# A change to a kernel

A Trainium2 kernel in Tile. Each change is traced through the code before it is run; then its result is given, and at the end why.

## The inputs

From the reference program:

~~~python
D_MODEL = 1024
BATCH = 1
SEQ = 256
DEPTH = 1
D_MIX = D_MODEL
D_POOL = D_MIX // 2
D_ATTN = D_MIX - D_POOL
POOL_WINDOWS = (2, 4, 8, 16)
N_POOL_GROUPS = len(POOL_WINDOWS)
POOL_GROUP_DIM = D_POOL // N_POOL_GROUPS
HEAD_DIM = 64
N_HEADS = D_ATTN // HEAD_DIM
DILATION_PAIRS = ((128, 1), (512, 4), (2048, 16))
Q_BLOCK = 128
D_PROJ_IN = D_POOL + 3 * D_ATTN
D_FF = 2816
N_MOD = 9
EPS = 1e-6
kernel_name = "hybrid_pool_dilated_attn_macaron_block"
_drawn_inputs = setup_inputs
def setup_inputs(seed: int = 0) -> dict:
    key = jax.random.key(seed)
    ks = jax.random.split(key, 20)
    f32 = jnp.float32
    L, D = DEPTH, D_MODEL
    def nrm(k, shape, fan_in, mult=1.0):
        return jax.random.normal(k, shape, f32) * (mult * fan_in ** -0.5)
    def gain(k, shape):
        return 1.0 + 0.05 * jax.random.normal(k, shape, f32)
    return {
        "x": jax.random.normal(ks[0], (BATCH, SEQ, D), f32),
        "c": jax.random.normal(ks[1], (BATCH, D), f32),
        "w_ada": nrm(ks[2], (L, D, N_MOD * D), D, 0.5),
        "b_ada": 0.02 * jax.random.normal(ks[3], (L, N_MOD * D), f32),
        "g_ffn1": gain(ks[4], (L, D)),
        "w1_gate": nrm(ks[5], (L, D, D_FF), D),
        "w1_up": nrm(ks[6], (L, D, D_FF), D),
        "w1_down": nrm(ks[7], (L, D_FF, D), D_FF),
        "g_mix": gain(ks[8], (L, D)),
        "w_in": nrm(ks[9], (L, D, D_PROJ_IN), D),
        "w_pool": nrm(ks[10], (L, N_POOL_GROUPS, POOL_GROUP_DIM, POOL_GROUP_DIM), POOL_GROUP_DIM),
        "pool_scale": gain(ks[11], (L, D_POOL)),
        "w_out": nrm(ks[12], (L, D_MIX, D), D_MIX),
        "g_ffn2": gain(ks[13], (L, D)),
        "w2_gate": nrm(ks[14], (L, D, D_FF), D),
        "w2_up": nrm(ks[15], (L, D, D_FF), D),
        "w2_down": nrm(ks[16], (L, D_FF, D), D_FF),
        "g_final": gain(ks[17], (D,)),
    }
def setup_inputs(seed=0):
    import zlib
    import numpy as np
    out = dict(_drawn_inputs(seed))
    spreads = {}
    factors = {'b_ada': 2.884, 'g_ffn1': 7.643, 'g_mix': 5.079, 'pool_scale': 5.448, 'g_ffn2': 7.552}
    for name, (base, spread) in spreads.items():
        noise = np.random.default_rng([zlib.crc32(name.encode()), seed]).standard_normal(out[name].shape)
        drawn = base * np.exp(spread * noise) if base else spread * noise
        out[name] = jnp.asarray(drawn.astype(out[name].dtype))
    for name, factor in factors.items():
        out[name] = (out[name] * factor).astype(out[name].dtype)
    return out
~~~

## The kernel

This version passes the check below.

~~~python
from contextlib import ExitStack
import numpy as np
import concourse.bass as bass
import concourse.tile as tile
from concourse import mybir
from concourse.bass import ts
from concourse.masks import make_identity
from concourse._compat import with_exitstack
F32 = mybir.dt.float32
F32R = mybir.dt.float32r
AF = mybir.ActivationFunctionType
ALU = mybir.AluOpType
AX = mybir.AxisListType
P = 128
S = 256
NT = S // P
D = 1024
KD = D // P
DFF = 2816
NCH = DFF // 256
NMOD = 9
HEADS = 8
DH = 64
WINDOWS = (2, 4, 8, 16)
EPS = 1e-6
SH1, SC1, GT1, SH2, SC2, GT2, SH3, SC3, GT3 = range(NMOD)
LEAD = 4
HOLD = 3
AHEAD = 5
URGENT = 400
THIRD = 2
ADA = -100
RAW = 3
PARTS = 12
def plan():
    def pairs(m):
        return [("ada", (m * KD + 2 * i, m * KD + 2 * i + 1)) for i in range(KD // 2)]
    def both(sc, sh):
        return [("ada", (sc * KD + j, sh * KD + j)) for j in range(KD)]
    def ffn(f, first):
        units = []
        for ci in range(first, NCH):
            units += [("gu", (f, ci, 0)), ("gu", (f, ci, 1))]
            if 0 < ci < NCH - HOLD + 1:
                units.append(("down", (f, ci - 1)))
        return units + [("down", (f, ci)) for ci in range(NCH - HOLD, NCH)]
    def weave(main, extra, start, stop):
        out, done = [], 0
        for i, u in enumerate(main):
            out.append(u)
            upto = min(max(i + 1 - start, 0), stop - start) * len(extra) // (stop - start)
            out += extra[done:upto]
            done = max(done, upto)
        return out
    order = []
    lead, third = both(SC1, SH1), both(SC3, SH3)
    for j in range(KD):
        order += [lead[j], ("lead", (0, j))]
    f1 = ffn(0, LEAD)
    f1 = f1[:2] + [("down", (0, ci)) for ci in range(LEAD - 1)] + f1[2:]
    order += weave(f1, pairs(GT1) + both(SC2, SH2) + pairs(GT2) + third[:THIRD], 2, len(f1) - 4)
    mix = [("win", (ci, h)) for ci in (1, 2, 3, 0) for h in range(2)] + [("wout", i) for i in range(4)]
    order += weave(mix, third[THIRD:], 3, 10)
    f2 = ffn(1, 0)
    order += weave(f2, pairs(GT3), 8, len(f2) - 8)
    return order
def pack(inp):
    def f(name):
        return np.asarray(inp[name])
    adaT = f("w_ada")[0].T.reshape(NMOD * KD, P, D)
    gu, down = [], []
    for i in (1, 2):
        g = f(f"w{i}_gate")[0].reshape(KD, P, NCH, 256)
        u = f(f"w{i}_up")[0].reshape(KD, P, NCH, 256)
        gu.append(np.stack([g, u], axis=3))
        down.append(f(f"w{i}_down")[0].reshape(NCH, 2, P, D))
    win = f("w_in")[0].reshape(2, 4, P, 4, 512)
    wout = f("w_out")[0].reshape(4, 2, P, D)
    order = plan()
    w = np.empty((len(order), P, 2048), np.float32)
    for i, (kind, a) in enumerate(order):
        if kind == "ada":
            w[i].reshape(P, 2, D)[:] = adaT[list(a)].transpose(1, 0, 2)
        elif kind == "lead":
            w[i].reshape(P, LEAD, 2, 256)[:] = gu[a[0]][a[1], :, :LEAD]
        elif kind == "gu":
            w[i].reshape(P, 4, 2, 256)[:] = gu[a[0]][4 * a[2]:4 * a[2] + 4, :, a[1]].transpose(1, 0, 2, 3)
        elif kind == "down":
            w[i].reshape(P, 2, D)[:] = down[a[0]][a[1]].transpose(1, 0, 2)
        elif kind == "win":
            w[i].reshape(P, 4, 512)[:] = win[a[1], :, :, a[0]].transpose(1, 0, 2)
        else:
            w[i].reshape(P, 2, D)[:] = wout[a].transpose(1, 0, 2)
    vec = np.concatenate([
        f("b_ada")[0].reshape(NMOD * KD, P).T,
        f("g_ffn1")[0].reshape(KD, P).T,
        f("g_mix")[0].reshape(KD, P).T,
        f("g_ffn2")[0].reshape(KD, P).T,
        f("pool_scale")[0].reshape(4, P).T,
    ], axis=1)
    x = f("x")[0].reshape(NT, P, D).transpose(1, 0, 2).reshape(P, NT * D)
    wpool = f("w_pool")[0].transpose(1, 0, 2).reshape(P, 4 * P)
    return {
        "w": w, "vec": np.ascontiguousarray(vec), "x": np.ascontiguousarray(x),
        "c": np.ascontiguousarray(f("c")), "gf": np.ascontiguousarray(f("g_final")).reshape(1, D),
        "wpool": np.ascontiguousarray(wpool), "band": band(), "bias": bias_table(),
    }
def band():
    t = np.arange(S)
    out = np.zeros((P, 4, 2 * P + 16), np.float32)
    for g, win in enumerate(WINDOWS):
        cnt = np.minimum(t + 1, win).astype(np.float64)
        d = t[None, :] - t[:, None]
        b = np.where((d >= 0) & (d < win), 1.0 / cnt[None, :], 0.0) - (d == 0)
        out[:, g, :P + 16] = b[:P, :P + 16]
        out[:, g, P + 16:] = b[P:, P:]
    return out
def bias_table():
    d = P + np.arange(P)[:, None] - np.arange(S)[None, :]
    cnt = (d <= 128).astype(int) + (d % 4 == 0) + (d % 16 == 0)
    ok = (d >= 0) & (cnt > 0)
    out = np.empty((P, HEADS, S), np.float32)
    for h in range(HEADS):
        slope = 2.0 ** -(8.0 * (h + 1) / HEADS)
        out[:, h] = np.where(ok, np.log(np.maximum(cnt, 1)) - slope * d, -1e30)
    return out.reshape(P, HEADS * S)
@with_exitstack
def block_kernel(ctx, tc, w, vec, x, c, gf, wpool, bandd, biasd, out):
    nc = tc.nc
    order = plan()
    const = ctx.enter_context(tc.tile_pool(name="const", bufs=1))
    rawp = ctx.enter_context(tc.tile_pool(name="rawp", bufs=RAW))
    hip = ctx.enter_context(tc.tile_pool(name="hip", bufs=PARTS))
    lop = ctx.enter_context(tc.tile_pool(name="lop", bufs=PARTS))
    npool = ctx.enter_context(tc.tile_pool(name="npool", bufs=3))
    work = ctx.enter_context(tc.tile_pool(name="work", bufs=2))
    dram = ctx.enter_context(tc.tile_pool(name="dram", bufs=1, space=bass.MemoryType.DRAM))
    accp = ctx.enter_context(tc.tile_pool(name="accp", bufs=4, space=bass.MemoryType.PSUM))
    psp = ctx.enter_context(tc.tile_pool(name="psp", bufs=4, space=bass.MemoryType.PSUM))
    mm = nc.tensor.matmul
    urgent = lambda: tc.high_priority(offset=URGENT)
    ffn1_pool = tc.tile_pool(name="ffn1", bufs=1, reuse_waits="tile")
    fp = [ffn1_pool.__enter__()]
    h = const.tile([P, NT * D], F32, name="h")
    crow = work.tile([P, D], F32, name="crow", tag="gt", bufs=1)[0:1, :]
    vecs = const.tile([P, vec.shape[1]], F32, name="vecs")
    nc.sync.dma_start(h[:, 0:D], x[:, 0:D])
    nc.scalar.dma_start(crow, c)
    nc.sync.dma_start(h[:, D:2 * D], x[:, D:2 * D])
    nc.scalar.dma_start(vecs, vec)
    G1, GM, G2, PS = NMOD * KD, NMOD * KD + KD, NMOD * KD + 2 * KD, NMOD * KD + 3 * KD
    mod = const.tile([P, NMOD * KD], F32, name="mod")
    acol = const.tile([P, 3 * KD], F32, name="acol")
    ident = const.tile([P, P], F32, name="ident")
    make_identity(nc, ident)
    wide = const.tile([P, P], F32, name="wide")
    nc.vector.tensor_scalar(wide, ident, float(D) ** 0.5, None, ALU.mult)
    mhalf = const.tile([P, 1], F32, name="mhalf")
    nc.gpsimd.memset(mhalf, -0.5)
    ones = const.tile([1, P], F32, name="ones")
    nc.vector.memset(ones, 1.0)
    cb = const.tile([P, D], F32, name="cb")
    pos = [0]
    ready = {}
    done_mod = set()
    place = {u: i for i, u in enumerate(order)}
    def fetch():
        i = pos[0]
        pos[0] += 1
        kind, a = order[i]
        raw = rawp.tile([P, 2048], F32, name=f"raw{i}", tag="raw")
        nc.sync.dma_start(raw, w[i])
        if kind == "ada":
            with tc.high_priority(offset=ADA if i >= 2 * KD else 0):
              for s, m in enumerate(a):
                junk = work.tile([P, D], mybir.dt.bfloat16, name=f"junk{m}", tag="junk", bufs=1)
                nc.vector.tensor_tensor_reduce(
                    junk, raw[:, ts(s, D)], cb, 1.0, vecs[:, m:m + 1], ALU.mult, ALU.add, mod[:, m:m + 1])
                done_mod.add(m)
            return
        his, los = [], []
        for s in range(2):
            hi = hip.tile([P, 1024], F32R, name=f"hi{i}_{s}", tag="hi")
            lo = lop.tile([P, 1024], F32R, name=f"lo{i}_{s}", tag="lo")
            n = 1024 // (2 if i == 1 else 1)
            for o in range(0, 1024, n):
                src = raw[:, s * 1024 + o:s * 1024 + o + n]
                nc.scalar.copy(hi[:, o:o + n], src)
                nc.vector.tensor_tensor(lo[:, o:o + n], src, hi[:, o:o + n].bitcast(F32), ALU.subtract)
            his.append(hi)
            los.append(lo)
        ready[(kind, a)] = (his, los)
    def cols(halves, i):
        return halves[i // 2][:, ts(i % 2, 512)]
    def want(kind, a):
        i = place[(kind, a)]
        n = sum(1 for k, _ in order[i + 1:pos[0]] if k != "ada") if pos[0] > i else -1
        while pos[0] < len(order) and n < AHEAD:
            n += order[pos[0]][0] != "ada"
            fetch()
        return ready[(kind, a)]
    def split(hi_ap, lo_ap, src):
        nc.scalar.copy(hi_ap, src)
        nc.vector.tensor_tensor(lo_ap, src, hi_ap.bitcast(F32), ALU.subtract)
    def scaled_ident(t, tag):
        ss = work.tile([P, 2], F32, name=f"ss{tag}", tag="ss")
        for b in range(2):
            sq = work.tile([P, 512], F32, name=f"sq{tag}{b}", tag="t2", bufs=3)
            nc.scalar.activation(sq, h[:, t * D + b * 512:t * D + b * 512 + 512], AF.Square, accum_out=ss[:, b:b + 1])
        v = work.tile([P, 1], F32, name=f"v{tag}", tag="v")
        nc.vector.tensor_scalar(v, ss[:, 0:1], ss[:, 1:2], D * EPS, ALU.add, ALU.add)
        r = work.tile([P, 1], F32, name=f"r{tag}", tag="r")
        nc.gpsimd.tensor_tensor(r, v, mhalf, ALU.pow)
        return r
    def normed_t(t, r, b, tag):
        dg = work.tile([P, P], F32, name=f"dg{tag}{b}", tag="dg")
        if b == 0:
            nc.vector.tensor_scalar(dg, wide, r, None, ALU.mult)
            normed_t.dg = dg
        pt = psp.tile([P, 4, P], F32, name=f"xt{tag}{b}", tag="ps")
        for i in range(4):
            mm(pt[:, i, :], h[:, t * D + (4 * b + i) * P:t * D + (4 * b + i + 1) * P], normed_t.dg, start=True, stop=True)
        return pt
    def new_n(tag):
        return (npool.tile([P, KD, P], F32R, name=f"nh{tag}", tag="nh"),
                npool.tile([P, KD, P], F32R, name=f"nl{tag}", tag="nl"))
    def norm_mod(t, which, shm, tag):
        r = scaled_ident(t, tag)
        nh, nl = new_n(tag)
        for b in range(2):
            pt = normed_t(t, r, b, tag)
            n32 = work.tile([P, 4, P], F32, name=f"n32{tag}{b}", tag="t2", bufs=3)
            for i in range(4):
                j = 4 * b + i
                a, s = acol[:, which * KD + j:which * KD + j + 1], mod[:, shm * KD + j:shm * KD + j + 1]
                if i % 2:
                    nc.scalar.activation(n32[:, i, :], pt[:, i, :], AF.Identity, bias=s, scale=a)
                else:
                    nc.vector.tensor_scalar(n32[:, i, :], pt[:, i, :], a, s, ALU.mult, ALU.add)
            split(nh[:, 4 * b:4 * b + 4, :], nl[:, 4 * b:4 * b + 4, :], n32)
        return nh, nl
    def scale_cols(which, scm, goff, lo=0, hi=KD):
        assert all(m * KD + j in done_mod for j in range(lo, hi) for m in (scm, scm - 1))
        nc.vector.scalar_tensor_tensor(
            acol[:, which * KD + lo:which * KD + hi], mod[:, scm * KD + lo:scm * KD + hi], 1.0,
            vecs[:, goff + lo:goff + hi], ALU.add, ALU.mult)
    def gate_rows(gtm, factor):
        assert all(gtm * KD + j in done_mod for j in range(KD))
        pt = psp.tile([KD, P], F32, name=f"gp{gtm}", tag="ps")
        nc.tensor.transpose(pt, mod[:, ts(gtm, KD)], ident)
        sb = work.tile([KD, P], F32, name=f"gs{gtm}", tag="gs", bufs=1)
        nc.scalar.activation(sb, pt, AF.Copy, scale=factor)
        d = dram.tile([KD, P], F32, name=f"gd{gtm}", tag=f"gd{gtm}")
        nc.scalar.dma_start(d, sb)
        g = work.tile([P, D], F32, name=f"gt{gtm}", tag="gt", bufs=1)
        nc.scalar.dma_start(g, d.rearrange("(o a) b -> o (a b)", o=1).to_broadcast([P, D]))
        return g
    def residual(t, accs, g, tag):
        for b in range(2):
            tmp = work.tile([P, 512], F32, name=f"res{tag}{t}{b}", tag="t2", bufs=3)
            nc.vector.tensor_tensor(tmp, accs[b], g[:, ts(b, 512)], ALU.mult)
            hs = h[:, t * D + b * 512:t * D + b * 512 + 512]
            nc.vector.tensor_tensor(hs, hs, tmp, ALU.add)
    def gemm(ps, nh, nl, k, whi, wlo, first, last):
        mm(ps, nh[:, k, :], whi, start=first, stop=False)
        mm(ps, nl[:, k, :], whi, start=False, stop=False)
        mm(ps, nh[:, k, :], wlo, start=False, stop=last)
    def ffn_chunk(f, ci, n, t):
        ps = psp.tile([P, 512], F32, name=f"gu{f}_{ci}_{t}", tag="ps")
        for hf in range(2):
            hi, lo = want("gu", (f, ci, hf))
            for k in range(4):
                gemm(ps, n[t][0], n[t][1], 4 * hf + k, cols(hi, k), cols(lo, k),
                     hf == 0 and k == 0, hf == 1 and k == 3)
        return ps
    def swiglu(f, ci, t, ps, pr=None):
        with urgent():
            sg = fp[0].tile([P, 256], F32, name=f"sg{f}_{ci}_{t}", tag="sg", bufs=2)
            nc.scalar.activation(sg, ps[:, 0:256], AF.Silu)
            if pr is None:
                pr = fp[0].tile([P, 256], F32, name=f"pr{f}_{ci}_{t}", tag="pr", bufs=4)
            nc.vector.tensor_tensor(pr, sg, ps[:, 256:512], ALU.mult)
        return pr
    def hidden_t(f, ci, t, pr):
        pt = psp.tile([P, 2, P], F32, name=f"ht{f}_{ci}_{t}", tag="ps")
        for i in range(2):
            nc.tensor.transpose(pt[:, i, :], pr[:, ts(i, P)], ident)
        hh = fp[0].tile([P, 2, P], F32R, name=f"hh{f}_{ci}_{t}", tag="hh", bufs=6)
        hl = fp[0].tile([P, 2, P], F32R, name=f"hl{f}_{ci}_{t}", tag="hl", bufs=6)
        with urgent():
            split(hh, hl, pt)
        return hh, hl
    def down(f, ci, t, hid, accs, banks=(0, 1)):
        hi, lo = want("down", (f, ci))
        hh, hl = hid
        for k in range(2):
            first, last = ci == 0 and k == 0, ci == NCH - 1 and k == 1
            for (a, ww, st, sp) in ((hh, hi, first, False), (hl, hi, False, False), (hh, lo, False, last)):
                for b in banks:
                    mm(accs[b], a[:, k, :], cols(ww, 2 * k + b), start=st, stop=sp)
    def new_acc(tag):
        return [[accp.tile([P, 512], F32, name=f"acc{tag}{t}{b}", tag="acc") for b in range(2)] for t in range(NT)]
    def ffn_rest(f, ci0, n, prev, accs, finish, gate):
        hid = {}
        for ci in range(ci0, NCH):
            ps0 = ffn_chunk(f, ci, n, 0)
            pr0 = swiglu(f, ci, 0, ps0)
            hid[ci - 1] = [hidden_t(f, ci - 1, t, prev[t]) for t in range(NT)]
            ps1 = ffn_chunk(f, ci, n, 1)
            pr1 = swiglu(f, ci, 1, ps1)
            if ci - 1 < NCH - HOLD:
                for t in range(NT):
                    down(f, ci - 1, t, hid[ci - 1][t], accs[t])
            prev = [pr0, pr1]
            if ci == NCH - 2:
                gate()
        last = range(NCH - HOLD, NCH)
        for ci in last[:-1]:
            down(f, ci, 0, hid[ci][0], accs[0])
        hid[NCH - 1] = [hidden_t(f, NCH - 1, t, prev[t]) for t in range(NT)]
        down(f, NCH - 1, 0, hid[NCH - 1][0], accs[0])
        finish(0)
        for banks in ((0, 1),) if f == 0 else ((0,), (1,)):
            for ci in last:
                down(f, ci, 1, hid[ci][1], accs[1], banks)
    for b in range(2):
        pc = psp.tile([P, 512], F32, name=f"pc{b}", tag="ps")
        mm(pc, ones, crow[:, ts(b, 512)], start=True, stop=True)
        nc.scalar.activation(cb[:, ts(b, 512)], pc, AF.Silu)
    xT = [fp[0].tile([P, 4, S], F32, name=f"xT{b}", tag="prl", bufs=2) for b in range(2)]
    for t in range(NT):
        sq = work.tile([P, D], mybir.dt.bfloat16, name=f"sqx{t}", tag="junk", bufs=1)
        v = work.tile([P, 1], F32, name=f"vx{t}", tag="v")
        ht = h[:, ts(t, D)]
        nc.vector.tensor_tensor_reduce(sq, ht, ht, 1.0, D * EPS, ALU.mult, ALU.add, v)
        r = work.tile([P, 1], F32, name=f"rx{t}", tag="r")
        nc.gpsimd.tensor_tensor(r, v, mhalf, ALU.pow)
        for b in range(2):
            pt = normed_t(t, r, b, f"x{t}")
            (nc.scalar.copy if b else nc.vector.tensor_copy)(xT[b][:, :, ts(t, P)], pt)
    n1 = [new_n(f"a{t}") for t in range(NT)]
    lead = [[(psp if t else accp).tile([P, 512], F32, name=f"ld{t}{ci}", tag="ps" if t else "acc")
             for t in range(NT)] for ci in range(LEAD)]
    for j in range(KD):
        hi, lo = want("lead", (0, j))
        with urgent():
            scale_cols(0, SC1, G1, j, j + 1)
            n32 = work.tile([P, S], F32, name=f"n32a{j}", tag="t2", bufs=3)
            nc.scalar.activation(n32, xT[j // 4][:, j % 4, :], AF.Identity, bias=mod[:, SH1 * KD + j:SH1 * KD + j + 1],
                                 scale=acol[:, j:j + 1])
            for t in range(NT):
                nh, nl = n1[t]
                split(nh[:, j, :], nl[:, j, :], n32[:, ts(t, P)])
        passes = ((0, hi), (1, hi), (0, lo))
        items = [(ci, t) for ci in range(LEAD) for t in range(NT)]
        if j < KD - 1:
            steps = [(p, it) for p in range(3) for it in items]
        else:
            steps = [(p, it) for it in items for p in range(3)]
        for p, (ci, t) in steps:
            a, ww = passes[p]
            mm(lead[ci][t], n1[t][a][:, j, :], cols(ww, ci), start=j == 0 and p == 0, stop=j == KD - 1 and p == 2)
    prl = [fp[0].tile([P, 4, 256], F32, name=f"prl{b}", tag="prl", bufs=2) for b in range(2)]
    prs = [[swiglu(0, ci, t, lead[ci][t], prl[ci // 2][:, 2 * (ci % 2) + t, :]) for t in range(NT)]
           for ci in range(LEAD)]
    nm = {}
    def finish1(t):
        with urgent():
            if t == 0:
                scale_cols(1, SC2, GM)
            residual(t, acc[t], nm["g"], "a")
            nm[t] = norm_mod(t, 1, SH2, f"b{t}")
    ps40 = ffn_chunk(0, LEAD, n1, 0)
    pr40 = swiglu(0, LEAD, 0, ps40)
    hids = [[hidden_t(0, ci, t, prs[ci][t]) for t in range(NT)] for ci in range(2)]
    ps41 = ffn_chunk(0, LEAD, n1, 1)
    pr41 = swiglu(0, LEAD, 1, ps41)
    acc = new_acc("f0")
    for ci in range(LEAD):
        if ci > 1:
            hids.append([hidden_t(0, ci, t, prs[ci][t]) for t in range(NT)])
        for t in range(NT):
            down(0, ci, t, hids[ci][t], acc[t])
    ffn_rest(0, LEAD + 1, n1, [pr40, pr41], acc, finish1, lambda: nm.update(g=gate_rows(GT1, 0.5)))
    ffn1_pool.__exit__(None, None, None)
    mix_pool = tc.tile_pool(name="mix", bufs=1, reuse_waits="tile")
    xp = mix_pool.__enter__()
    bands = xp.tile([P, 4, 2 * P + 16], F32, name="bands")
    wp = xp.tile([P, 4 * P], F32, name="wp")
    nc.scalar.dma_start(bands, bandd)
    nc.scalar.dma_start(wp, wpool)
    def zchunk(ci, t, tag):
        ps = accp.tile([P, 512], F32, name=f"zp{ci}{t}", tag="acc")
        for hf in range(2):
            hi, lo = want("win", (ci, hf))
            for k in range(4):
                gemm(ps, nm[t][0], nm[t][1], 4 * hf + k, cols(hi, k), cols(lo, k),
                     hf == 0 and k == 0, hf == 1 and k == 3)
        z = xp.tile([P, 512], F32, name=f"z{ci}{t}", tag="z", bufs=4)
        with urgent():
            (nc.vector.tensor_copy if t else nc.scalar.copy)(z, ps)
        return z
    def heads_t(z, dst, t, tag):
        pt = psp.tile([P, 4, P], F32, name=f"qt{tag}{t}", tag="ps")
        for i in range(4):
            nc.tensor.transpose(pt[:, i, :], z[:, ts(i, P)], ident)
        (nc.vector.tensor_copy if t else nc.scalar.copy)(dst[:, :, ts(t, P)], pt)
    qT = xp.tile([P, 4, S], F32, name="qT")
    kT = xp.tile([P, 4, S], F32, name="kT")
    probs = {}
    def scores(hd):
        hp, o = hd // 2, (hd % 2) * DH
        ps = psp.tile([P, 384], F32, name=f"sc{hd}", tag="ps")
        mm(ps[:, 0:P], qT[o:o + DH, hp, 0:P], kT[o:o + DH, hp, 0:P], start=True, stop=True)
        mm(ps[:, P:3 * P], qT[o:o + DH, hp, P:S], kT[o:o + DH, hp, :], start=True, stop=True)
        if hd % 2 == 0:
            scores.bias = xp.tile([P, 2 * S], F32, name=f"bias{hd}", tag="bias", bufs=2)
            nc.scalar.dma_start(scores.bias, biasd[:, hd * S:hd * S + 2 * S])
        bias = scores.bias[:, ts(hd % 2, S)]
        p = xp.tile([P, 384], F32, name=f"p{hd}", tag="p", bufs=3)
        nc.vector.scalar_tensor_tensor(p[:, 0:P], ps[:, 0:P], DH ** -0.5, bias[:, P:S],
                                       ALU.mult, ALU.add)
        nc.vector.scalar_tensor_tensor(p[:, P:3 * P], ps[:, P:3 * P], DH ** -0.5, bias,
                                       ALU.mult, ALU.add)
        mx = work.tile([P, 2], F32, name=f"mx{hd}", tag="mx", bufs=4)
        den = work.tile([P, 2], F32, name=f"den{hd}", tag="den", bufs=4)
        rec = work.tile([P, 2], F32, name=f"rec{hd}", tag="rec", bufs=4)
        for t, sl in ((0, slice(0, P)), (1, slice(P, 3 * P))):
            nc.vector.tensor_reduce(mx[:, t:t + 1], p[:, sl], axis=AX.X, op=ALU.max, negate=True)
            nc.scalar.activation(p[:, sl], p[:, sl], AF.Exp, bias=mx[:, t:t + 1], accum_out=den[:, t:t + 1])
        nc.vector.reciprocal(rec, den)
        for t, sl in ((0, slice(0, P)), (1, slice(P, 3 * P))):
            nc.vector.tensor_scalar(p[:, sl], p[:, sl], rec[:, t:t + 1], None, ALU.mult)
        probs[hd] = p
    def heads_out(hp, v, y):
        pts = []
        for hd in (2 * hp, 2 * hp + 1):
            pt = psp.tile([P, 3, P], F32, name=f"pt{hd}", tag="ps")
            for i in range(3):
                nc.tensor.transpose(pt[:, i, :], probs[hd][:, ts(i, P)], ident)
            sb = xp.tile([P, 384], F32, name=f"pts{hd}", tag="pts", bufs=2)
            (nc.vector.tensor_copy if hd % 2 else nc.scalar.copy)(sb, pt.rearrange("p a b -> p (a b)"))
            pts.append(sb)
        ps = psp.tile([P, S], F32, name=f"yt{hp}", tag="ps")
        for e in range(2):
            hd = 2 * hp + e
            o = slice(e * DH, e * DH + DH)
            mm(ps[o, :], v[0][:, ts(hd, DH)], pts[e][:, 0:S], start=True, stop=False)
            mm(ps[o, P:S], v[1][:, ts(hd, DH)], pts[e][:, S:384], start=False, stop=True)
        for t in range(NT):
            split(y[t][0][:, 4 + hp, :], y[t][1][:, 4 + hp, :], ps[:, ts(t, P)])
    def pool_group(g, u, y):
        ps = psp.tile([P, S], F32, name=f"po{g}", tag="ps")
        mm(ps[:, 0:P], u[0][:, ts(g, P)], bands[:, g, 0:P], start=True, stop=True)
        mm(ps[:, P:S], u[1][:, ts(g, P)], bands[:, g, P + 16:], start=True, stop=False)
        mm(ps[:, P:P + 16], u[0][:, ts(g, P)], bands[:, g, P:P + 16], start=False, stop=True)
        pl = xp.tile([P, S], F32, name=f"pl{g}", tag="pl", bufs=1)
        nc.scalar.copy(pl, ps)
        p2 = psp.tile([P, S], F32, name=f"pw{g}", tag="ps")
        mm(p2, wp[:, ts(g, P)], pl, start=True, stop=True)
        sc = vecs[:, PS + g:PS + g + 1]
        for t in range(NT):
            yh, yl = y[t]
            nc.scalar.activation(yh[:, g, :], p2[:, ts(t, P)], AF.Copy, scale=sc)
            nc.vector.scalar_tensor_tensor(yl[:, g, :], p2[:, ts(t, P)], sc, yh[:, g, :].bitcast(F32),
                                           ALU.mult, ALU.subtract)
    q0 = zchunk(1, 0, "t")
    k0 = zchunk(2, 0, "t")
    finish1(1)
    with urgent():
        heads_t(q0, qT, 0, "q")
        heads_t(k0, kT, 0, "k")
    q1 = zchunk(1, 1, "t")
    k1 = zchunk(2, 1, "t")
    v0 = zchunk(3, 0, "v")
    with urgent():
        heads_t(q1, qT, 1, "q")
        heads_t(k1, kT, 1, "k")
        for hd in range(4):
            scores(hd)
    v1 = zchunk(3, 1, "v")
    y = [new_n(f"y{t}") for t in range(NT)]
    v = (v0, v1)
    u0 = zchunk(0, 0, "u")
    with urgent():
        heads_out(0, v, y)
        for hd in range(4, 6):
            scores(hd)
        heads_out(1, v, y)
        for hd in range(6, 8):
            scores(hd)
    u1 = zchunk(0, 1, "u")
    with urgent():
        for g in range(4):
            pool_group(g, (u0, u1), y)
    heads_out(2, v, y)
    heads_out(3, v, y)
    acc2 = new_acc("m")
    def wout(t, banks):
        for i in range(4):
            hi, lo = want("wout", i)
            yh, yl = y[t]
            for kk in range(2):
                k = 2 * i + kk
                for (a, ww, st, sp) in ((yh, hi, k == 0, False), (yl, hi, False, False), (yh, lo, False, k == KD - 1)):
                    for b in banks:
                        mm(acc2[t][b], a[:, k, :], cols(ww, 2 * kk + b), start=st, stop=sp)
    n3 = {}
    def finish2(t):
        with urgent():
            if t == 0:
                scale_cols(2, SC3, G2)
            residual(t, acc2[t], nm["g2"], "m")
            n3[t] = norm_mod(t, 2, SH3, f"c{t}")
    nm["g2"] = gate_rows(GT2, 1.0)
    wout(0, (0, 1))
    finish2(0)
    wout(1, (0, 1))
    mix_pool.__exit__(None, None, None)
    ffn2_pool = tc.tile_pool(name="ffn2", bufs=1, reuse_waits="tile")
    fp[0] = ffn2_pool.__enter__()
    ps00 = ffn_chunk(1, 0, n3, 0)
    pr00 = swiglu(1, 0, 0, ps00)
    ps10 = ffn_chunk(1, 1, n3, 0)
    pr10 = swiglu(1, 1, 0, ps10)
    finish2(1)
    ps01 = ffn_chunk(1, 0, n3, 1)
    pr01 = swiglu(1, 0, 1, ps01)
    acc3 = new_acc("f1")
    hid = [hidden_t(1, 0, 0, pr00), hidden_t(1, 0, 1, pr01)]
    ps11 = ffn_chunk(1, 1, n3, 1)
    pr11 = swiglu(1, 1, 1, ps11)
    for t in range(NT):
        down(1, 0, t, hid[t], acc3[t])
    gfb = fp[0].tile([P, D], F32, name="gfb")
    nc.scalar.dma_start(gfb, gf.to_broadcast([P, D]))
    def finish3(t):
        with urgent():
            residual(t, acc3[t], nm["g3"], "f")
            r = scaled_ident(t, f"o{t}")
            o = fp[0].tile([P, D], F32, name=f"o{t}", tag="o", bufs=2)
            rr = work.tile([P, 1], F32, name=f"rr{t}", tag="rr")
            nc.vector.tensor_scalar(rr, r, float(D) ** 0.5, None, ALU.mult)
            for b in range(2):
                sl = ts(b, 512)
                nc.vector.tensor_tensor(o[:, sl], h[:, t * D + b * 512:t * D + b * 512 + 512], gfb[:, sl], ALU.mult)
            nc.vector.tensor_scalar(o[:, 0:512], o[:, 0:512], rr, None, ALU.mult)
            nc.sync.dma_start(out[t * P:(t + 1) * P, 0:512], o[:, 0:512])
            nc.scalar.activation(o[:, 512:D], o[:, 512:D], AF.Copy, scale=rr)
            nc.scalar.dma_start(out[t * P:(t + 1) * P, 512:D], o[:, 512:D])
    ffn_rest(1, 2, n3, [pr10, pr11], acc3, finish3, lambda: nm.update(g3=gate_rows(GT3, 0.5)))
    finish3(1)
    ffn2_pool.__exit__(None, None, None)
_INS = ["w", "vec", "x", "c", "gf", "wpool", "band", "bias"]
_OUTS = [((S, D), "float32")]
def kernel(**inputs):
    import concourse.bacc as _bacc
    from concourse.bass_utils import run_bass_kernel_spmd as _run
    packed = pack(inputs)
    nc = _bacc.Bacc("TRN2", target_bir_lowering=False, num_devices=1)
    arrays, args = {}, []
    for name in _INS:
        a = np.ascontiguousarray(packed[name])
        arrays[f"in_{name}_dram"] = a
        args.append(nc.dram_tensor(f"in_{name}_dram", a.shape, mybir.dt.from_np(a.dtype), kind="ExternalInput").ap())
    for i, (shape, dtype) in enumerate(_OUTS):
        dt = mybir.dt.from_np(np.dtype(dtype))
        args.append(nc.dram_tensor(f"out_{i}_dram", shape, dt, kind="ExternalOutput").ap())
    with tile.TileContext(nc) as tc:
        block_kernel(tc, *args)
    r = _run(nc, [arrays], core_ids=[0])
    return np.asarray(r.results[0]["out_0_dram"]).reshape(1, S, D)
~~~

## The check

Each version is built for the chip and then run in the instruction-level simulator with its race detector on. The run must end, and the outputs must be finite and agree with the reference within bounds. A version can fail by a data race, a semaphore race, a deadlock, NaN or inf, wrong values, a read of memory that it has not written, or a refusal by the build. The simulator fills memory that was never written with NaN and refuses most reads of bytes that still belong to an earlier tile. Tile gives a tile its slot at its first write; tiles of one tag take their slots in the order in which the code first writes them, while other ready work may be reordered; a deadlock over slots is found when the kernel is built.

## Change 1, to the kernel above

~~~diff
--- before.py
+++ after.py
@@ -25,13 +25,14 @@
 EPS = 1e-6
 SH1, SC1, GT1, SH2, SC2, GT2, SH3, SC3, GT3 = range(NMOD)
 LEAD = 4
-HOLD = 3
+HOLD = 4
 AHEAD = 5
 URGENT = 400
 THIRD = 2
+WOUT = (2, 3, 0, 1)
 ADA = -100
-RAW = 3
-PARTS = 12
+RAW = 4
+PARTS = 11
 def plan():
     def pairs(m):
         return [("ada", (m * KD + 2 * i, m * KD + 2 * i + 1)) for i in range(KD // 2)]
@@ -58,9 +59,9 @@
         order += [lead[j], ("lead", (0, j))]
     f1 = ffn(0, LEAD)
     f1 = f1[:2] + [("down", (0, ci)) for ci in range(LEAD - 1)] + f1[2:]
-    order += weave(f1, pairs(GT1) + both(SC2, SH2) + pairs(GT2) + third[:THIRD], 2, len(f1) - 4)
-    mix = [("win", (ci, h)) for ci in (1, 2, 3, 0) for h in range(2)] + [("wout", i) for i in range(4)]
-    order += weave(mix, third[THIRD:], 3, 10)
+    order += weave(f1, pairs(GT1) + both(SC2, SH2) + pairs(GT2) + third[:THIRD], 2, len(f1) - 6)
+    mix = [("win", (ci, h)) for ci in (1, 2, 3, 0) for h in range(2)] + [("wout", i) for i in WOUT]
+    order += weave(mix, third[THIRD:], 4, 10)
     f2 = ffn(1, 0)
     order += weave(f2, pairs(GT3), 8, len(f2) - 8)
     return order
@@ -153,7 +154,7 @@
     acol = const.tile([P, 3 * KD], F32, name="acol")
     ident = const.tile([P, P], F32, name="ident")
     make_identity(nc, ident)
-    wide = const.tile([P, P], F32, name="wide")
+    wide = fp[0].tile([P, P], F32, name="wide", tag="pr", bufs=4)
     nc.vector.tensor_scalar(wide, ident, float(D) ** 0.5, None, ALU.mult)
     mhalf = const.tile([P, 1], F32, name="mhalf")
     nc.gpsimd.memset(mhalf, -0.5)
@@ -173,9 +174,8 @@
         if kind == "ada":
             with tc.high_priority(offset=ADA if i >= 2 * KD else 0):
               for s, m in enumerate(a):
-                junk = work.tile([P, D], mybir.dt.bfloat16, name=f"junk{m}", tag="junk", bufs=1)
                 nc.vector.tensor_tensor_reduce(
-                    junk, raw[:, ts(s, D)], cb, 1.0, vecs[:, m:m + 1], ALU.mult, ALU.add, mod[:, m:m + 1])
+                    raw[:, ts(s, D)], raw[:, ts(s, D)], cb, 1.0, vecs[:, m:m + 1], ALU.mult, ALU.add, mod[:, m:m + 1])
                 done_mod.add(m)
             return
         his, los = [], []
@@ -202,18 +202,19 @@
     def split(hi_ap, lo_ap, src):
         nc.scalar.copy(hi_ap, src)
         nc.vector.tensor_tensor(lo_ap, src, hi_ap.bitcast(F32), ALU.subtract)
-    def scaled_ident(t, tag):
+    def rstd(t, tag):
         ss = work.tile([P, 2], F32, name=f"ss{tag}", tag="ss")
         for b in range(2):
             sq = work.tile([P, 512], F32, name=f"sq{tag}{b}", tag="t2", bufs=3)
             nc.scalar.activation(sq, h[:, t * D + b * 512:t * D + b * 512 + 512], AF.Square, accum_out=ss[:, b:b + 1])
         v = work.tile([P, 1], F32, name=f"v{tag}", tag="v")
-        nc.vector.tensor_scalar(v, ss[:, 0:1], ss[:, 1:2], D * EPS, ALU.add, ALU.add)
+        nc.vector.tensor_scalar(v, ss[:, 0:1], ss[:, 1:2], 1.0 / D, ALU.add, ALU.mult)
+        nc.vector.tensor_scalar(v, v, EPS, None, ALU.add)
         r = work.tile([P, 1], F32, name=f"r{tag}", tag="r")
         nc.gpsimd.tensor_tensor(r, v, mhalf, ALU.pow)
         return r
     def normed_t(t, r, b, tag):
-        dg = work.tile([P, P], F32, name=f"dg{tag}{b}", tag="dg")
+        dg = fp[0].tile([P, P], F32, name=f"dg{tag}{b}", tag="sg", bufs=2)
         if b == 0:
             nc.vector.tensor_scalar(dg, wide, r, None, ALU.mult)
             normed_t.dg = dg
@@ -225,10 +226,14 @@
         return (npool.tile([P, KD, P], F32R, name=f"nh{tag}", tag="nh"),
                 npool.tile([P, KD, P], F32R, name=f"nl{tag}", tag="nl"))
     def norm_mod(t, which, shm, tag):
-        r = scaled_ident(t, tag)
+        r = rstd(t, tag)
         nh, nl = new_n(tag)
         for b in range(2):
-            pt = normed_t(t, r, b, tag)
+            xs = work.tile([P, 512], F32, name=f"xs{tag}{b}", tag="t2", bufs=3)
+            nc.scalar.activation(xs, h[:, t * D + b * 512:t * D + b * 512 + 512], AF.Copy, scale=r)
+            pt = psp.tile([P, 4, P], F32, name=f"xt{tag}{b}", tag="ps")
+            for i in range(4):
+                nc.tensor.transpose(pt[:, i, :], xs[:, ts(i, P)], ident)
             n32 = work.tile([P, 4, P], F32, name=f"n32{tag}{b}", tag="t2", bufs=3)
             for i in range(4):
                 j = 4 * b + i
@@ -285,8 +290,8 @@
         pt = psp.tile([P, 2, P], F32, name=f"ht{f}_{ci}_{t}", tag="ps")
         for i in range(2):
             nc.tensor.transpose(pt[:, i, :], pr[:, ts(i, P)], ident)
-        hh = fp[0].tile([P, 2, P], F32R, name=f"hh{f}_{ci}_{t}", tag="hh", bufs=6)
-        hl = fp[0].tile([P, 2, P], F32R, name=f"hl{f}_{ci}_{t}", tag="hl", bufs=6)
+        hh = fp[0].tile([P, 2, P], F32R, name=f"hh{f}_{ci}_{t}", tag="hh", bufs=8)
+        hl = fp[0].tile([P, 2, P], F32R, name=f"hl{f}_{ci}_{t}", tag="hl", bufs=8)
         with urgent():
             split(hh, hl, pt)
         return hh, hl
@@ -329,7 +334,7 @@
         nc.scalar.activation(cb[:, ts(b, 512)], pc, AF.Silu)
     xT = [fp[0].tile([P, 4, S], F32, name=f"xT{b}", tag="prl", bufs=2) for b in range(2)]
     for t in range(NT):
-        sq = work.tile([P, D], mybir.dt.bfloat16, name=f"sqx{t}", tag="junk", bufs=1)
+        sq = hip.tile([P, D], F32, name=f"sqx{t}", tag="hi")
         v = work.tile([P, 1], F32, name=f"vx{t}", tag="v")
         ht = h[:, ts(t, D)]
         nc.vector.tensor_tensor_reduce(sq, ht, ht, 1.0, D * EPS, ALU.mult, ALU.add, v)
@@ -385,10 +390,6 @@
     ffn1_pool.__exit__(None, None, None)
     mix_pool = tc.tile_pool(name="mix", bufs=1, reuse_waits="tile")
     xp = mix_pool.__enter__()
-    bands = xp.tile([P, 4, 2 * P + 16], F32, name="bands")
-    wp = xp.tile([P, 4 * P], F32, name="wp")
-    nc.scalar.dma_start(bands, bandd)
-    nc.scalar.dma_start(wp, wpool)
     def zchunk(ci, t, tag):
         ps = accp.tile([P, 512], F32, name=f"zp{ci}{t}", tag="acc")
         for hf in range(2):
@@ -450,14 +451,18 @@
         for t in range(NT):
             split(y[t][0][:, 4 + hp, :], y[t][1][:, 4 + hp, :], ps[:, ts(t, P)])
     def pool_group(g, u, y):
+        bands = xp.tile([P, 2 * P + 16], F32, name=f"bands{g}", tag="bands", bufs=2)
+        nc.scalar.dma_start(bands, bandd[:, g])
+        wp = xp.tile([P, P], F32, name=f"wp{g}", tag="wp", bufs=2)
+        nc.scalar.dma_start(wp, wpool[:, ts(g, P)])
         ps = psp.tile([P, S], F32, name=f"po{g}", tag="ps")
-        mm(ps[:, 0:P], u[0][:, ts(g, P)], bands[:, g, 0:P], start=True, stop=True)
-        mm(ps[:, P:S], u[1][:, ts(g, P)], bands[:, g, P + 16:], start=True, stop=False)
-        mm(ps[:, P:P + 16], u[0][:, ts(g, P)], bands[:, g, P:P + 16], start=False, stop=True)
+        mm(ps[:, 0:P], u[0][:, ts(g, P)], bands[:, 0:P], start=True, stop=True)
+        mm(ps[:, P:S], u[1][:, ts(g, P)], bands[:, P + 16:], start=True, stop=False)
+        mm(ps[:, P:P + 16], u[0][:, ts(g, P)], bands[:, P:P + 16], start=False, stop=True)
         pl = xp.tile([P, S], F32, name=f"pl{g}", tag="pl", bufs=1)
         nc.scalar.copy(pl, ps)
         p2 = psp.tile([P, S], F32, name=f"pw{g}", tag="ps")
-        mm(p2, wp[:, ts(g, P)], pl, start=True, stop=True)
+        mm(p2, wp, pl, start=True, stop=True)
         sc = vecs[:, PS + g:PS + g + 1]
         for t in range(NT):
             yh, yl = y[t]
@@ -497,12 +502,13 @@
     heads_out(3, v, y)
     acc2 = new_acc("m")
     def wout(t, banks):
-        for i in range(4):
+        for n, i in enumerate(WOUT):
             hi, lo = want("wout", i)
             yh, yl = y[t]
             for kk in range(2):
                 k = 2 * i + kk
-                for (a, ww, st, sp) in ((yh, hi, k == 0, False), (yl, hi, False, False), (yh, lo, False, k == KD - 1)):
+                for (a, ww, st, sp) in ((yh, hi, n + kk == 0, False), (yl, hi, False, False),
+                                        (yh, lo, False, n == 3 and kk == 1)):
                     for b in banks:
                         mm(acc2[t][b], a[:, k, :], cols(ww, 2 * kk + b), start=st, stop=sp)
     n3 = {}
@@ -527,9 +533,10 @@
     ps01 = ffn_chunk(1, 0, n3, 1)
     pr01 = swiglu(1, 0, 1, ps01)
     acc3 = new_acc("f1")
-    hid = [hidden_t(1, 0, 0, pr00), hidden_t(1, 0, 1, pr01)]
+    hid = [hidden_t(1, 0, 0, pr00)]
     ps11 = ffn_chunk(1, 1, n3, 1)
     pr11 = swiglu(1, 1, 1, ps11)
+    hid.append(hidden_t(1, 0, 1, pr01))
     for t in range(NT):
         down(1, 0, t, hid[t], acc3[t])
     gfb = fp[0].tile([P, D], F32, name="gfb")
@@ -537,16 +544,14 @@
     def finish3(t):
         with urgent():
             residual(t, acc3[t], nm["g3"], "f")
-            r = scaled_ident(t, f"o{t}")
+            r = rstd(t, f"o{t}")
             o = fp[0].tile([P, D], F32, name=f"o{t}", tag="o", bufs=2)
-            rr = work.tile([P, 1], F32, name=f"rr{t}", tag="rr")
-            nc.vector.tensor_scalar(rr, r, float(D) ** 0.5, None, ALU.mult)
             for b in range(2):
                 sl = ts(b, 512)
                 nc.vector.tensor_tensor(o[:, sl], h[:, t * D + b * 512:t * D + b * 512 + 512], gfb[:, sl], ALU.mult)
-            nc.vector.tensor_scalar(o[:, 0:512], o[:, 0:512], rr, None, ALU.mult)
+            nc.vector.tensor_scalar(o[:, 0:512], o[:, 0:512], r, None, ALU.mult)
             nc.sync.dma_start(out[t * P:(t + 1) * P, 0:512], o[:, 0:512])
-            nc.scalar.activation(o[:, 512:D], o[:, 512:D], AF.Copy, scale=rr)
+            nc.scalar.activation(o[:, 512:D], o[:, 512:D], AF.Copy, scale=r)
             nc.scalar.dma_start(out[t * P:(t + 1) * P, 512:D], o[:, 512:D])
     ffn_rest(1, 2, n3, [pr10, pr11], acc3, finish3, lambda: nm.update(g3=gate_rows(GT3, 0.5)))
     finish3(1)
~~~

### Trace

1. The hunks, in the diff's order.
- Constants: `HOLD` 4, `RAW` 4 (8 KiB slots), `PARTS` 11 (4 KiB hi and lo slots), new `WOUT`.
- `plan`: the f1 weave ends at `len(f1) - 6`; wout units are reordered; the mix weave starts at 4.
- `wide` moves from const to `fp[0]` tag "pr".
- `fetch`: the reduction writes its products over `raw`; `junk` is gone.
- `rstd` replaces `scaled_ident`, with new scaling; `dg` moves to tag "sg".
- `norm_mod`: ScalarE scales `h` into `xs` (tag t2), then TensorE transposes it.
- hh/hl have 8 slots; `sqx` moves to tag "hi".
- `bands` and `wp` load per group, two slots each.
- `wout` start/stop flags follow the new order.
- One `hidden_t` moves later; `finish3` uses `r` directly.

2. Do plan and consumer agree for HOLD=4? The plan emits `down(ci-1)` for `0 < ci < 8`, so downs 0..6 are inline and 7..10 form the tail. `ffn_rest` tests `ci - 1 < NCH - HOLD`, that is below 7: at ci=7 it runs down 6, at ci=8 none. `last` is 7..10. In f1 the order is gu4 twice, down 0,1,2,3, then gu5 twice and down 4, which is the consumer's order.

3. Are the modulation columns traced before their asserts? f1 has 2+3+20=25 units and its weave ends at 19, which is after gu9. GT1 comes first in the extras, before the gate at ci=9. SC2/SH2 and GT2 are fetched by the time of chunk 10, before `finish1(0)`. In the mix list of 12, six remaining third units spread over units 5..10, the tenth unit being the second wout. All of those are fetched before `finish2(0)` asserts SC3/SH3. For f2, units 0..24 end at gu8 and the weave stops at 25, so GT3 is fetched before the ci=9 gate. All asserts hold.

4. Do 8 hh/hl slots suffice? Held at the tail are 7_0, 7_1, 8_0, 8_1, 9_0, 9_1, 10_0, 10_1, exactly eight. Chunk 10's tiles take the slots of chunk 6, whose `down` is issued at ci=7. For t=1 nothing more is allocated. No cycle.

5. Can 11 hi/lo slots deadlock? At `want("gu",(f,10,1))` the look-ahead asks for down 7..10 and, in f1, win(1,0). gu10 holds 4 slots and downs 7,8,9 hold 6, leaving one. The remainder waits for gu10's release after chunk 10 t=1, which needs none of the waiting tiles. In the tail, downs 7..10 hold 8 slots until the t=1 pass; win(1,0) takes 2 and half of win(1,1) takes 1. Nothing in the t=0 or t=1 pass needs win, so down 7's second pass frees slots.
 Mix: win1 and win2 hold 8 while q0 and k0 run; q1 then k1 release them. Wout's four units hold 8 across both t passes. In ffn2, gu0 and gu1 hold 8 slots and down 0 uses 2 of the 3 left. Every need is at most 10.

6. Can raw slots block? With win(1,1) half split, its raw and the next three fill RAW=4 during the f1 tail. A later ada unit then waits. The tail and `finish1(0)` use only SC2/SH2 and GT1, fetched earlier, so the chain unwinds.

7. Is the in-place reduction legal? Output and first input are both `raw[:, ts(s, D)]`, F32, same addresses. The Trainium skill, VectorE page, warns about partial overlap under the 2-port modes; these two inputs are separate SBUF tensors, a form with no 2-port mode, and the overlap is exact. The s=0 and s=1 halves are disjoint, so no operand is spoiled before its use.

8. `wide` and `dg`: `fp = [ffn1_pool.__enter__()]` stands above both. `wide` is first in "pr", whose slots are at least 512 bytes; its last reader is `nc.vector.tensor_scalar(dg, wide, r, ...)` in the x phase, since `norm_mod` no longer calls `normed_t`. The b=1 `dg` tile is never written and so takes no slot; the b=1 matmuls read `normed_t.dg`, written at b=0. The "sg" slots free after those matmuls.

9. `sqx` is [P, 1024] F32 in a 4096-byte "hi" slot, written by the reduction before any `want`. It is never read, so its release does not wait on a consumer, and later hi tiles write their F32R data in full.

10. Scaling: the x phase keeps `D * EPS` as the reduction's initial value and `wide` = 32·I, giving rsqrt(mean+eps). `rstd` computes (ss0+ss1)/1024, adds EPS, then takes pow -0.5: already the rstd. `norm_mod` scales by `r` and `finish3` drops the 32 factor. Is a factor of 32 lost anywhere? The only remaining user of `wide` is the x path, so no.

11. `norm_mod` layout: `xs` is [token, 512]; each transpose yields [feature, token] in `pt[:, i, :]`, as h.T @ diag did. One psp bank holds four 512-byte blocks. t2 order is sq0, sq1, xs0, n32_0, xs1, n32_1 over three slots; each is consumed before the next round needs it. ScalarE reads SBUF `h` after `residual` wrote it, an edge Tile tracks.

12. Pool group: `bandd[:, g]` is [P, 272]; slices 0:128, 128:144 and 144:272 match `band()`. `wpool[:, ts(g, P)]` is the former `wp` slice. Group 2 reuses group 0's slot after its matmuls. DMA writes SBUF only, and Tile orders it.

13. `wout`: order 2,3,0,1 appears in both plan and consumer; `k = 2 * i + kk` still matches `pack`, keyed by a. `start` is true only at n=0, kk=0 on the yh·hi pass, once per bank; the last yh·lo pass stops. The PSUM page's rule that the group's first matmul clears the bits is met.

14. Moved `hidden_t`: pr00, pr10, pr01, pr11 fill four "pr" slots. The next, pr2_0, takes pr00's slot, freed by the first `hidden_t`. `down(1, 0, 1)` follows the append, so `hid[1]` exists.

15. Space, in bytes per partition: const about 14112, raw 32768, hi and lo 90112, npool 24576, work about 11328, total 172896. The largest phase pool is ffn2: 2048+4096+16384+4096+8192=34816. The sum is 207712 against about 208 KiB. Mix is 32384 and ffn1 30720, both smaller.

16. The forecast is a pass. The riskiest new access is the four-chunk hold over 11 weight slots; it is closed by `down` for t=1 needing only tiles already resident, with 8 held. Residual doubt is over scheduling around the "hi" and raw slots.

Verdict before the run: it passes the check (chance of passing: 85 in 100).

### Result

The version passed the check.

## Why change 1 passed

A near version deadlocked:

~~~text
DeadlockException: Deadlock detected!
Tile sqx1_130 (needed by I-132, InstCustomDveAnt from kernel.py::332) is waiting for a slot of tag 'prl' of pool 'ffn1' (bufs=2); all of that tag's slots are held by xT0_108, xT1_109.
Tile hi13_0_275 (needed by I-276, InstTensorCopy from kernel.py::185) is waiting for a slot of tag 'hi' of pool 'hip' (bufs=12); all of that tag's slots are held by hi11_0_232, hi11_1_235, hi1_0_168, hi1_1_173, hi3_0_184, hi3_1_187, hi5_0_196, hi5_1_199, hi7_0_208, hi7_1_211, hi9_0_220, hi9_1_223.
[cut]
~~~

From that version to this one (the hunks that bear on the fault; 14 others are left out):

~~~diff
--- before.py
+++ after.py
@@ -327,5 +335,5 @@
     xT = [fp[0].tile([P, 4, S], F32, name=f"xT{b}", tag="prl", bufs=2) for b in range(2)]
     for t in range(NT):
-        sq = fp[0].tile([P, 4, 256], F32, name=f"sqx{t}", tag="prl", bufs=2).rearrange("p a b -> p (a b)")
+        sq = hip.tile([P, D], F32, name=f"sqx{t}", tag="hi")
         v = work.tile([P, 1], F32, name=f"vx{t}", tag="v")
         ht = h[:, ts(t, D)]
~~~

The place most easily broken is the scratch output of the x-phase reduction, which has to sit in some tag's slot. Here it is `sq = hip.tile([P, D], F32, name=f"sqx{t}", tag="hi")`. Each `sqx` is written once and never read, so its slot frees when the reduction ends, before the weight halves need it; no holder in "hi" at that point waits on it.

The near version put it in tag "prl" with `bufs=2`. Its message names the holders: `sqx1_130` waits while `xT0_108, xT1_109` hold both slots. Both xT tiles get their first writes in the t=0 trip, from the copies into `xT[b][:, :, ts(t, P)]`, ahead of `sqx1`. They are released only after the `n32` activations read them, which need the t=1 columns, which need `r` from the reduction that writes `sqx1`. That is a cycle. The "hi" line in the message likely follows from it: no lead matmul can run, so twelve hi tiles stay held.

The rule is the settled one: a slot is given at first write, in code order within a tag. The passing version leaves "prl" to xT, then to `prl`, which is written after xT's readers. The earlier passing kernel kept this scratch in "junk".

On a chip. No chip run of this version is shown, and a pass in the simulator leaves that open.

The trace in hindsight. The forecast was right. Step 9 decided it: `sqx` in a "hi" slot, "never read", so nothing holds it.

Step 5 holds in "Every need is at most 10": in ffn2 gu0 and gu1 take 8 slots and down 0 two, and look-ahead puts the first half of the next gate/up unit in the eleventh; the need stays 10. The run settles the doubt over the "hi" and raw slots for the build and simulator.

Step 15's totals rest on slot sizes it only partly lists ("about"); the build accepted the space.

To carry over. When a scratch output moves to another tag, check that no tile already holding that tag's slots waits, through its readers, on the instruction that writes the scratch.
